# A change to a kernel

A Trainium2 kernel in raw Bass. Each change is traced through the code before it is run; then its result is given, and at the end why.

## The inputs

From the reference program:

~~~python
D_MODEL = 1024
BATCH = 1
SEQ = 512
DEPTH = 2
GRID_W = 64
CTX_LEN = 256
N_EVEN = (DEPTH + 1) // 2
N_ODD = DEPTH // 2
EPS = 1e-6
ROPE_BASE = 10000.0
RET_HEADS = 4
RET_DK = 128
RET_DV = 128
RET_CHUNK = 128
RET_QK = RET_HEADS * RET_DK
RET_VW = RET_HEADS * RET_DV
LRU_WIDTH = 512
LRU_BLOCKS = 8
LRU_BLOCK = LRU_WIDTH // LRU_BLOCKS
LRU_CONV = 4
LRU_C = 8.0
AB_SPLITS = (RET_QK, 2 * RET_QK, 2 * RET_QK + RET_VW, 2 * RET_QK + 2 * RET_VW,
             2 * RET_QK + 2 * RET_VW + LRU_WIDTH)
AB_IN = 2 * RET_QK + 2 * RET_VW + 2 * LRU_WIDTH
AB_MIX = RET_VW + LRU_WIDTH
MLA_HEADS = 16
MLA_NOPE = 64
MLA_ROPE = 32
MLA_V = 64
MLA_Q_RANK = 384
MLA_KV_RANK = 256
MLA_IN = MLA_Q_RANK + MLA_KV_RANK + MLA_ROPE
MLA_Q_BLOCK = 128
MLA_SCALE = (MLA_NOPE + MLA_ROPE) ** -0.5
MOE_GROUPS = 4
MOE_PER_GROUP = 8
MOE_EXPERTS = MOE_GROUPS * MOE_PER_GROUP
MOE_TOPK = 2
MOE_HIDDEN = 512
MOE_BLOCK = 128
kernel_name = 'hybrid_retention_rglru_mla_hmoe_dit'
~~~

The reference program's inputs, by name, type and shape:

~~~text
x: float32 [1, 512, 1024]
c: float32 [1, 1024]
ctx: float32 [1, 256, 1024]
c_ctx: float32 [1024]
ada_w: float32 [2, 1024, 6144]
ada_b: float32 [2, 6144]
norm_g: float32 [2, 2, 1024]
ab_w_in: float32 [1, 1024, 3072]
ab_w_out: float32 [1, 1024, 1024]
ret_decay_logit: float32 [1, 2, 4]
lru_conv_w: float32 [1, 4, 512]
lru_conv_b: float32 [1, 512]
lru_gate_w: float32 [1, 2, 2, 8, 64, 64]
lru_gate_b: float32 [1, 2, 2, 512]
lru_lambda: float32 [1, 2, 512]
mla_w_in: float32 [1, 1024, 672]
mla_q_norm_g: float32 [1, 384]
mla_kv_norm_g: float32 [1, 256]
mla_w_uq: float32 [1, 384, 1536]
mla_w_ukv: float32 [1, 256, 2048]
mla_w_out: float32 [1, 1024, 1024]
moe_group_w: float32 [2, 1024, 4]
moe_group_b: float32 [2, 4]
moe_expert_w: float32 [2, 1024, 32]
moe_expert_b: float32 [2, 32]
moe_w_gate: float32 [2, 32, 1024, 512]
moe_w_up: float32 [2, 32, 1024, 512]
moe_w_down: float32 [2, 32, 512, 1024]
final_norm_g: float32 [1024]
~~~

## The kernel

This version passes the check below. Parts that the changes do not touch are left out, as marked.

~~~python
import math
from contextlib import ExitStack
import numpy as np
import concourse.bass as bass
from concourse import mybir
F32 = mybir.dt.float32
I32 = mybir.dt.int32
ALU = mybir.AluOpType
ACT = mybir.ActivationFunctionType
AX = mybir.AxisListType.X
P = 128
DM = 1024
SEQ = 512
CTX = 256
TOK = CTX + SEQ
# ... lines 16 to 22 left out
RH, RD = 4, 128
# ... lines 24 to 29 left out
AH, NOPE, ROPE, VD = 16, 64, 32, 64
# ... lines 31 to 60 left out
    def ps(self, name, shape, dt=F32):
        return self.stack.enter_context(self.nc.psum_tensor(f"{self.tag}_{name}", shape, dt))
# ... lines 63 to 68 left out
    V = nc.vector
# ... lines 70 to 75 left out
def constants(nc, c):
    with Scope(nc, "const") as s:
# ... lines 78 to 80 left out
        def _(pool):
            nc.gpsimd.memset(c.ident[:], 0.0).then_inc(zeroed, 1)
            nc.gpsimd.memset(c.ones[:], 1.0).then_inc(zeroed, 1)
            pool.wait_ge(zeroed, 2)
            nc.gpsimd.affine_select(out=c.ident[:], in_=c.ident[:], compare_op=ALU.not_equal, fill=1.0,
# ... lines 86 to 125 left out
class NormModulate(RowNorm):
    def __init__(self, nc, c, a, s, layer, sub, t0, x_ready, h_out=None, sb=None, hT_free=None,
# ... lines 128 to 136 left out
        self.tp = [s.ps(f"ntp{i}", [P, 4, P]) for i in range(2 * pairs)]
# ... lines 138 to 186 left out
        V = self.nc.vector
# ... lines 188 to 210 left out
    def bank(self, t, half):
        return self.tp[2 * (t % self.pairs) + half]
    def transpose(self, pe, t):
        pe.wait_ge(self.h_done, t + 1)
        for half in range(2):
            if t >= self.pairs:
                pe.wait_ge(self.ev_dve if half else self.ev_act, t - self.pairs + 1)
            for j in range(4):
                k = 4 * half + j
                last = self.nc.tensor.transpose(self.bank(t, half)[:, j, :], self.h[:, t % self.HB, k * P:(k + 1) * P],
                                                self.c.ident[:])
            last.then_inc(self.tr_done, 1)
    def first_half(self, act, t):
# ... lines 224 to 226 left out
        self.nc.scalar.copy(self.c.hT[:, 0:4, t * P:(t + 1) * P], self.bank(t, 0)[:]).then_inc(self.ev_act, 1)
    def second_half(self, eng, t, copy=None):
# ... lines 229 to 231 left out
        (copy or self.nc.vector.tensor_copy)(self.c.hT[:, 4:8, t * P:(t + 1) * P], self.bank(t, 1)[:]).then_inc(self.ev_dve, 1)
# ... lines 233 to 247 left out
def ab_project(nc, c, a, k, hT, rows, u, yT, space):
    with Scope(nc, "abp") as s:
        S = 2
# ... lines 251 to 254 left out
        NC = NW + LT
        NB = NC + 4 * LT
# ... lines 257 to 265 left out
        RI = s.sb("ri", [P, 4 * TOK])
        R, I = ([RI[:, (2 * n + i) * TOK:(2 * n + i + 1) * TOK] for i in range(2)] for n in range(2))
# ... lines 268 to 294 left out
        ps = [s.ps(f"ps{i}", [P, 512]) for i in range(RB)]
# ... lines 296 to 330 left out
        def channels_out(copy, i):
            b, (ct, o, n) = groups[i]
            at = (U_LAT if o else U_CTX) if b == 4 else o
            return copy((u if b == 4 else yT)[:, ct, at:at + n], ps[i % RB][:, 0:n])
# ... lines 335 to 435 left out
        def _(pe):
# ... lines 437 to 441 left out
            def x_transposes(t):
                pe.wait_ge(scaled, t + 1)
                for half in range(2):
                    if t >= 2:
                        pe.wait_ge(tr_dve if half else tr_act, t - 1)
                    for j in range(4):
                        kk = 4 * half + j
                        last = nc.tensor.transpose(xps[2 * (t % 2) + half][:, j * P:(j + 1) * P],
                                                   xn[t % 2][:, kk * P:(kk + 1) * P], c.ident[:])
# ... lines 451 to 453 left out
            nc.tensor.transpose(laid_cols, laid[:], c.ident[0:NL, 0:NL]).then_inc(laid_tr, 1)
# ... lines 455 to 461 left out
            for n in range(4):
                last = nc.tensor.transpose(mod_cols[:, n, :], bias0[:, n * P:(n + 1) * P], c.ident[:])
# ... lines 464 to 506 left out
        def _(act):
# ... lines 508 to 527 left out
            for t in range(NT):
                act.wait_ge(tr, 2 * t + 1)
                nc.scalar.copy(hT[:, 0:4, t * P:(t + 1) * P],
# ... lines 531 to 539 left out
            for i in range(C):
# ... lines 541 to 545 left out
                channels_out(nc.scalar.copy, i).then_inc(ev_act, 1)
            act.wait_ge(cols_set, 3)
            act.wait_ge(n4_done, 1)
            def row_groups(lo, hi):
                for i in range(C + lo, C + hi):
# ... lines 551 to 554 left out
                    else:
                        nc.scalar.copy(rows[:, b, t, :], ps[i % RB][:]).then_inc(ev_act, 1)
            for j, (d, ct) in enumerate(UNITS):
# ... lines 558 to 561 left out
                for g in range(2):
                    for e, (o, m) in enumerate(PARTS):
                        for half in range(2):
                            at = (half + g) % 2 * LB
                            nc.scalar.activation((R, I)[g][j % 2][half * LB:(half + 1) * LB, o:o + m],
# ... lines 567 to 569 left out
                nc.scalar.activation(R[j % 2], R[j % 2], ACT.Tanh, scale=n4[:, d * LT + ct:d * LT + ct + 1]).then_inc(th, 1)
# ... lines 571 to 577 left out
        def _(dve):
# ... lines 579 to 590 left out
            turned = laid_cols[:, NC:NB].rearrange("p (d g c) -> p d g c", d=2, g=2)[:, :, 1, :]
            for half in range(2):
                V.tensor_copy(inputs[half * LB:(half + 1) * LB], turned[(1 - half) * LB:(2 - half) * LB]).then_inc(cols_set, 1)
# ... lines 594 to 642 left out
            for j, (d, ct) in enumerate(UNITS):
                if j in out_before:
                    ada_out(out_before[j])
                r_, i_ = R[j % 2], I[j % 2]
# ... lines 647 to 701 left out
        V = nc.vector
# ... lines 703 to 720 left out
        link(V.scalar_tensor_tensor(out=k.sp[:], in0=acc[:], scalar=2.0, in1=z[:], op0=ALU.mult, op1=ALU.add))
# ... lines 722 to 741 left out
def retention(nc, c, a, k, rows, qT, kT, w, w_ready, gate, gate_ready, ms):
    ORDER = (list(range(NT)), list(range(CT))[::-1] + list(range(CT, NT))[::-1])
    with Scope(nc, "ret") as s:
# ... lines 745 to 752 left out
        (trq, trk, evq, evk, vz_done, u_done, st_done, sc, sc_ev, o_done, o_ev, qx_done,
         chain, squared, tail) = (s.sem(n) for n in (
             "trq", "trk", "evq", "evk", "vz_done", "u_done", "st_done", "sc",
             "sc_ev", "o_done", "o_ev", "qx_done", "chain", "squared", "tail"))
# ... lines 757 to 777 left out
        def _(pe):
            def transposes(t):
                for x, ps, ev, tr in ((q_t, tq, evq, trq), (k_t, tk, evk, trk)):
                    if t >= 1:
                        pe.wait_ge(ev, t)
                    for h in range(RH):
                        last = nc.tensor.transpose(ps[:, h, :], x[:, t, h * RD:(h + 1) * RD], c.ident[:])
# ... lines 785 to 808 left out
            for t in range(NT):
# ... lines 810 to 820 left out
                last.then_inc(o_done, 1)
        @block.scalar
        def _(act):
            for t in range(NT):
                act.wait_ge(trq, t + 1)
                nc.scalar.copy(qT[:, :, t * P:(t + 1) * P], tq[:]).then_inc(evq, 1)
                act.wait_ge(trk, t + 1)
                nc.scalar.copy(kT[:, :, t * P:(t + 1) * P], tk[:]).then_inc(evk, 1)
            nc.scalar.activation(rows[:, 3], rows[:, 3], ACT.Silu).then_inc(tail, 1)
            for t in range(NT):
                act.wait_ge(o_done, t + 1)
                nc.scalar.copy(rows[:, 0, t, :].rearrange("p (h e) -> p h e", h=RH), op[t % 2][:]).then_inc(o_ev, 1)
        @block.vector
        def _(dve):
# ... lines 835 to 852 left out
            for t in range(NT):
                if t >= 2:
                    dve.wait_ge(o_done, t - 1)
# ... lines 856 to 863 left out
def ab_output(nc, c, a, gate, rows, yT, w, w_ready, ms, ew):
    with Scope(nc, "abo") as s:
# ... lines 866 to 870 left out
        tp = [s.ps(f"tp{i}", [P, RH, P]) for i in range(2)]
        ps = [s.ps(f"ps{i}", [P, 512]) for i in range(4)]
        chain, root_done, r_done, tr, tr_ev, mm, x_done = (
            s.sem(n) for n in ("chain", "root_done", "r_done", "tr", "tr_ev", "mm", "x_done"))
        logits = tp[0][:].rearrange("p h n -> p (h n)")[:, 0:NT * ROUTES].rearrange("p (t n) -> p t n", t=NT)
# ... lines 876 to 889 left out
        def _(act):
            act.wait_ge(norm.eps_set, 1)
            nc.scalar.activation(root[:], ms[:], ACT.Sqrt, scale=1.0 / RD, bias=norm.eps[:]).then_inc(root_done, 1)
            for t in range(NT):
                act.wait_ge(tr, t + 1)
                nc.scalar.copy(rT[:, :, t * P:(t + 1) * P], tp[t % 2][:]).then_inc(tr_ev, 1)
# ... lines 896 to 928 left out
        def _(pe):
            for t in range(NT):
# ... lines 931 to 933 left out
                for h in range(RH):
                    last = nc.tensor.transpose(tp[t % 2][:, h, :], ret[:, t, h * RD:(h + 1) * RD], c.ident[:])
# ... lines 936 to 959 left out
    for half in range(2):
# ... lines 961 to 987 left out
def mla_inputs(nc, c, a, hT, k):
# ... lines 989 to 992 left out
    with Scope(nc, "mlain") as s:
        w, wq, wkv, q = k.w_in, k.wq, k.wkv, k.q
        take = carve(k.QT[:].rearrange("p h n -> p (h n)"))
# ... lines 996 to 1004 left out
        ps = [s.ps(f"ps{i}", [P, 512]) for i in range(RB)]
        tp = [s.ps(f"tp{i}", [P, 4, P]) for i in range(2)]
# ... lines 1007 to 1020 left out
        def copy_out(eng_copy, eng_scale, i, kind, x, b):
# ... lines 1022 to 1030 left out
            return [eng_scale(k.QT[:, x + (AH // 2 if kind == "qr" else 0), :], bank[:])]
# ... lines 1032 to 1041 left out
        def _(pe):
            wv = wkv[:].rearrange("p k (h two n) -> p k h two n", two=2, n=VD)
            def group(i):
# ... lines 1045 to 1066 left out
                else:
                    pe.wait_ge(rot, L)
                    for t in range(L):
                        if kind == "qr":
                            last = nc.tensor.transpose(bank[:, t * P:(t + 1) * P], k.qr[:, t, x * P:(x + 1) * P], c.ident[:])
                        else:
                            for e in range(2):
                                h = 2 * x + e
                                last = nc.tensor.matmul(bank[NOPE * e:NOPE * (e + 1), t * P:(t + 1) * P],
                                                           q[:, t, h * QD:h * QD + NOPE], c.ident[:], start=True, stop=True)
                last.then_inc(mm, 1)
            def turned(n, columns):
                pe.wait_ge(rows_done, n + 1)
                if n >= 2:
                    pe.wait_ge(tr_ev, n - 1)
                for j, col in enumerate(columns):
                    last = nc.tensor.transpose(tp[n % 2][0:col.shape[1], j, :], col, c.ident[:])
                last.then_inc(tr, 1)
            for i in range(IN_END):
                group(i)
            for t in range(NT):
                turned(t, [k.kv[:, t, j * P:(j + 1) * P] for j in range(KVR // P)] + [k.kr[:, t, :]])
# ... lines 1089 to 1092 left out
            for t in range(L):
                turned(NT + t, [p[:, t, j * P:(j + 1) * P] for j in range(QR // P)])
# ... lines 1095 to 1098 left out
        def _(act):
            def evict(i):
                act.wait_ge(mm, i + 1)
                copies = copy_out(nc.scalar.copy, lambda o, x: nc.scalar.mul(o, x, MLA_SCALE), i, *groups[i])
# ... lines 1103 to 1121 left out
            roots(NK, NK + L, QR)
            for i in range(IN_END, len(groups), 2):
                evict(i)
        @block.vector
        def _(dve):
            link = Chain(dve, chain)
            V = nc.vector
            def evict(i):
                dve.wait_ge(mm, i + 1)
                copies = copy_out(V.tensor_copy, lambda o, x: V.tensor_scalar(o, x, MLA_SCALE, None, ALU.mult),
                                  i, *groups[i])
                copies[-1].then_inc(evs[1], 1)
            def inverse(n, lo, hi, width):
                cols = slice(lo, hi)
                dve.wait_ge(root_done, n)
                rms_rows(V, link, rstd[:, cols], root[:, cols], ms[:, cols], tmp[:, cols], width)
            def rotate(x1, x2, co, si, ta, tb, o1, o2, spread=lambda x: x):
                link(V.tensor_tensor(ta, x1, si, ALU.mult))
                link(V.tensor_tensor(tb, x2, si, ALU.mult))
                link(V.tensor_tensor(x1, x1, co, ALU.mult))
                link(V.tensor_tensor(x2, x2, co, ALU.mult))
                link(V.tensor_tensor(o1, spread(x1), spread(tb), ALU.subtract))
                return V.tensor_tensor(o2, spread(x2), spread(ta), ALU.add)
            def rows_kv(t):
                V.tensor_scalar(k.kv[:, t, :], k.kv[:, t, :], rstd[:, t:t + 1], None,
                                ALU.mult).then_inc(rows_done, 1)
            V.memset(eps[:], EPS).then_inc(set_, 1)
            dve.wait_ge(g_ready, 48)
            turns = k.kr[:, CT:NT, :].rearrange("p t (r n) -> p t r n", r=4)
            x1, x2 = (turns[:, :, :, i * (ROPE // 2):(i + 1) * (ROPE // 2)] for i in range(2))
            co, si = (cs[:, i, :, None, :].to_broadcast([P, L, 4, ROPE // 2]) for i in range(2))
            link(rotate(x1, x2, co, si, ka, kb, x1, x2))
            inverse(1, 0, NK, KVR)
            for t in range(NT):
                rows_kv(t)
            for i in range(1, IN_END, 2):
                evict(i)
            for t in range(NT):
                dve.wait_ge(tr, t + 1)
                V.tensor_tensor(k.ckT[:, :, t * P:(t + 1) * P], tp[t % 2][:, 0:KVR // P, :],
                                g[:, QR // P:, None].to_broadcast([P, KVR // P, P]), ALU.mult)
                V.tensor_copy(k.krT[:, t * P:(t + 1) * P], tp[t % 2][:, KVR // P, :]).then_inc(tr_ev, 1)
            inverse(2, NK, NK + L, QR)
            for t in range(L):
                V.tensor_scalar(p[:, t, :], p[:, t, :], rstd[:, NK + t:NK + t + 1], None,
                                ALU.mult).then_inc(rows_done, 1)
            for i in range(IN_END + 1, V_END, 2):
                evict(i)
            for t in range(L):
                dve.wait_ge(tr, NT + t + 1)
                V.tensor_tensor(k.cqT[:, :, t * P:(t + 1) * P], tp[(NT + t) % 2][:, 0:QR // P, :],
                                g[:, 0:QR // P, None].to_broadcast([P, QR // P, P]), ALU.mult).then_inc(tr_ev, 1)
            for i in range(V_END + 1, len(groups), 2):
                evict(i)
                if i + 1 == Q_END:
                    evicted(dve, Q_END - 1)
                    evicted(dve, Q_END - 2)
                    for t in range(L):
                        x = q[:, t, :].rearrange("p (h n) -> p h n", n=QD)
                        x1, x2 = x[:, :, NOPE:NOPE + ROPE // 2], x[:, :, NOPE + ROPE // 2:]
                        co, si = (cs[:, j, t, None, :].to_broadcast([P, AH, ROPE // 2]) for j in range(2))
                        twice = k.qr[:, t, :].rearrange("p (h r n) -> p h r n", h=AH, r=2)
                        o1, o2 = (twice[:, :, :, i * (ROPE // 2):(i + 1) * (ROPE // 2)] for i in range(2))
                        rotate(x1, x2, co, si, ta, tb, o1, o2,
                               lambda v: v[:, :, None, :].to_broadcast([P, AH, 2, ROPE // 2])).then_inc(rot, 1)
                        dve.wait_ge(rot, t + 1)
def attention(nc, c, a, k):
    L = NT - CT
    H = AH // 2
    GROUPS = [(j, half) for j in range(AH // 2) for half in range(2)]
    UNITS = [(2 * j + e, 2 * half + t) for j, half in GROUPS for t in range(2) for e in range(2)]
    N, M = len(UNITS), len(GROUPS)
    R = 4
    QN = 2 * P
    KEYS = (1, 2, 2, 1)
    with Scope(nc, "att") as s:
        space = [k.cqT[:].rearrange("p a b -> p (a b)"), k.ckT[:].rearrange("p a b -> p (a b)")]
        pr = [space[i // 2][:, (i % 2) * TOK:(i % 2 + 1) * TOK] for i in range(R)]
        flat = c.hT[:].rearrange("p k n -> p (k n)")
        pT = [flat[:, i * 2 * NT * QN:(i + 1) * 2 * NT * QN].rearrange("p (e k q) -> p e k q", e=2, k=NT) for i in range(2)]
# ... lines 1202 to 1215 stand in the diff
            load_gates(sp, c, k.gate, k.gate_ready, 1, 0, 1)
            sp.wait_ge(k.gate_ready, 16)
        @block.tensor
        def _(pe):
            def scores(p):
                h, t = UNITS[2 * p]
                j, tile = h // 2, slice(t * P, (t + 1) * P)
                if p >= 1:
                    pe.wait_ge(ex, 2 * p)
                for b in range(2):
                    keys = slice(b * HALF, (b + 1) * HALF)
                    for e in range(2):
                        rows = slice(NOPE * e, NOPE * (e + 1))
                        nc.tensor.matmul(sc[e][:, b, 0:HALF], k.QT[rows, j, tile], k.KT[rows, j, keys], start=True, stop=False)
                for e in range(2):
                    for b in range(2):
                        keys = slice(b * HALF, (b + 1) * HALF)
                        rows = slice(NOPE * e + ROPE * b, NOPE * e + ROPE * (b + 1))
                        last = nc.tensor.matmul(sc[e][:, b, 0:HALF], k.QT[rows, H + j, tile], k.krT[rows, keys],
                                                start=False, stop=True)
                    last.then_inc(sc_done, 1)
            def values(g, lo, hi):
                j, half = GROUPS[g]
# ... lines 1239 to 1250 stand in the diff
            scores(0)
            for n in range(N):
# ... lines 1253 to 1264 stand in the diff
                    values(n // 4 - 1, sum(KEYS[:u]), sum(KEYS[:u + 1]))
            values(M - 1, 0, NT)
        @block.scalar
        def _(act):
            def evict(n):
# ... lines 1270 to 1280 stand in the diff
                    act.wait_ge(tr, 2 * (n - R) + 2)
                nc.scalar.activation(pr[n % R].rearrange("p (b m) -> p b m", b=2), sc[n % 2][:, :, 0:HALF], ACT.Exp, bias=nmax[:, n % R:n % R + 1],
                                     accum_out=tot[:, n % R:n % R + 1]).then_inc(ex, 1)
            for n in range(0, N, 2):
                if n >= 2:
                    evict(n - 2)
                exponent(n)
                exponent(n + 1)
                if n >= 2:
                    evict(n - 1)
                if n >= 8 and n % 4 == 0:
                    output(n // 4 - 2)
            evict(N - 2)
            evict(N - 1)
            output(M - 2)
            output(M - 1)
        @block.vector
        def _(dve):
            V = nc.vector
            def maximum(n):
                dve.wait_ge(sc_done, n + 1)
                if n >= R:
                    dve.wait_ge(ex, n - R + 1)
                V.tensor_reduce(nmax[:, n % R:n % R + 1], sc[n % 2][:, :, 0:HALF], mybir.AxisListType.XY,
                                ALU.max, negate=True).then_inc(mx, 1)
            def scale(n):
                i = slice(n % R, n % R + 1)
                dve.wait_ge(ex, n + 1)
                V.reciprocal(inv[:, i], tot[:, i]).then_inc(inv_done, 1)
                dve.wait_ge(inv_done, n + 1)
                V.tensor_scalar(pr[n % R], pr[n % R], inv[:, i], None, ALU.mult).then_inc(scaled, 1)
            def evict(n):
# ... lines 1313 to 1324 stand in the diff
                scale(n + 1)
            evict(N - 2)
            evict(N - 1)
def mla_output(nc, c, a, k, ew):
    L = NT - CT
    with Scope(nc, "mlao") as s:
        w = k.wo
        oT = k.QT[:, 0:KD, :]
        tmp = [k.cqT[:, i, :] for i in range(2)]
        ps = [s.ps(f"ps{i}", [P, 512]) for i in range(4)]
        mm, x_done, chain = (s.sem(n) for n in ("mm", "x_done", "chain"))
        logits = s.ps("logits", [P, L, ROUTES])[:]
        spare = carve(k.QT[:, AH // 2:].rearrange("p h n -> p (h n)"))
        norm = NormModulate(nc, c, a, s, 1, 1, CT, lambda eng, t: eng.wait_ge(x_done, 2 * t + 2), c.h_rows,
                            lambda name, shape: spare(name, shape) if name in ("nmb", "nh") else s.sb(name, shape),
                            logits=logits)
        block = s.block()
        @block.sync
        def _(sp):
            norm.load(sp)
            norm.load_router(sp)
            ew.load_early(sp)
            norm.store(sp)
        @block.tensor
        def _(pe):
            pe.wait_ge(k.wo_ready, 16)
            for n in range(2 * L):
                t, half = divmod(n, 2)
                if n >= 4:
                    pe.wait_ge(x_done, n - 3)
                for j in range(KD):
                    last = nc.tensor.matmul(ps[n % 4][:], oT[:, j, t * P:(t + 1) * P], w[:, j, half * 512:(half + 1) * 512],
                                            start=(j == 0), stop=(j == KD - 1))
                last.then_inc(mm, 1)
                if half and t >= 1:
                    norm.transpose(pe, t - 1)
                if half and t >= 2:
                    norm.logits(pe, t - 2)
            norm.logits(pe, L - 2)
            norm.transpose(pe, L - 1)
            norm.logits(pe, L - 1)
        @block.scalar
        def _(act):
            for t in range(L):
                norm.square(act, t)
                if t >= 1:
                    norm.first_half(act, t - 1)
            norm.first_half(act, L - 1)
        @block.vector
        def _(dve):
            link = Chain(dve, chain)
            norm.prepare(dve)
            for t in range(L):
                if t >= 1:
                    norm.scale(dve, link, t - 1)
                add_gated(nc, dve, link, c, k.gate, t, CT, ps, tmp, mm, x_done)
                if t >= 1:
                    norm.second_half(dve, t - 1)
            norm.scale(dve, link, L - 1)
            norm.second_half(dve, L - 1)
            norm.logits_out(dve)
        @block.gpsimd
        def _(pool):
            for t in range(L):
                norm.shift(pool, t)
def mla_buffers(s):
    k = Box()
    k.held = Scope(s.nc, "mlakv").__enter__()
    k.KT = k.held.sb("KT", [P, AH // 2, TOK], side="right")
    k.krT = k.held.sb("krT", [P, TOK], side="right")
    k.cqT = s.sb("cqT", [P, QR // P, SEQ])
    k.ckT = s.sb("ckT", [P, KVR // P, TOK])
    k.V = k.held.sb("V", [P, NT, AH * VD], side="right")
    IN = QR + KVR + ROPE
    k.w_in = k.V[:].rearrange("p t n -> p (t n)")[:, 0:KD * IN].rearrange("p (k n) -> p k n", k=KD)
    k.kv = k.cqT[:].rearrange("p c n -> p (c n)").rearrange("p (t n) -> p t n", t=NT)
    k.kr = s.sb("kr", [P, NT, 4 * ROPE])
    k.w_in_ready = s.sem("w_in_ready")
    return k
def load_w_in(sp, a, k):
    sp.dma_start(k.w_in, a["mla_w_in"][0].rearrange("(k p) n -> p k n", p=P)).then_inc(k.w_in_ready, 16)
def mla_layer(nc, c, a, k):
    L = NT - CT
    with Scope(nc, "mlak") as s:
# ... lines 1409 to 1411 left out
        k.QT = s.sb("QT", [P, AH, L * P])
        with Scope(nc, "mlaw") as s1:
            k.wq = s1.sb("wq", [P, QR // P, AH * (NOPE + ROPE)])
            k.wkv = s1.sb("wkv", [P, KVR // P, AH * (NOPE + VD)])
# ... lines 1416 to 1427 left out
def routing(nc, c, layer, t0, r, s, take, take_low, banks):
# ... lines 1429 to 1431 left out
    NB = E + OVB
# ... lines 1433 to 1437 left out
    both = take("both", [P, T, E])
# ... lines 1439 to 1471 left out
    def tensor(pe):
        def turn_over(n):
            for _ in range(n):
                nc.tensor.matmul(banks[3], c.ident[:], c.X[:, NT - 1, 0:banks[3].shape[1]], start=True, stop=True)
# ... lines 1476 to 1490 left out
        V = nc.vector
# ... lines 1492 to 1505 left out
        link(V.scalar_tensor_tensor(out=e8[3], in0=e8[1], scalar=-1e30, in1=e8[0], op0=ALU.mult, op1=ALU.add))
# ... lines 1507 to 1530 left out
        link(V.scalar_tensor_tensor(out=starts, in0=starts, scalar=float(E - 1), in1=ioE,
                                    op0=ALU.add, op1=ALU.subtract))
        of_expert(starts, start)
        link(V.scalar_tensor_tensor(out=blk, in0=nb, scalar=0.0, in1=start, op0=ALU.is_gt, op1=ALU.mult))
# ... lines 1535 to 1542 left out
        link(V.scalar_tensor_tensor(out=row, in0=nb, scalar=-float(CAP), in1=pos, op0=ALU.mult, op1=ALU.add))
# ... lines 1544 to 1547 left out
        link(V.scalar_tensor_tensor(out=r.slot[:, 0:2 * T], in0=blk, scalar=float(CAP), in1=row,
                                    op0=ALU.mult, op1=ALU.add))
# ... lines 1550 to 1560 left out
class ExpertWeights:
    def __init__(self, nc, a, layer, early):
# ... lines 1563 to 1567 left out
        self.place(early)
    def place(self, pieces):
        for kind, q in pieces:
            shape = [P, HT_N, DM] if kind == "d" else [P, KD, HID]
            self.buf[kind, q] = self.scope.sb(f"w{kind}{q}", shape, side="right")
    def place_rest(self):
        self.rest = [(kind, q) for q in range(SLOTS) for kind in "gud" if (kind, q) not in self.early]
        self.place(self.rest)
# ... lines 1576 to 1594 left out
def further_blocks(nc, c, a, layer, t0, r, s, buf, before):
# ... lines 1596 to 1632 left out
    def tensor(pe):
        num = asked(pe)
        with pe.If(num > 0):
            with pe.Fori(0, OVB) as b:
                with pe.If(b < num):
                    pe.wait_ge(x_ready, b * 16 + 16)
                    for k in range(KD):
                        last = nc.tensor.transpose(xps[k // 4][:, k % 4, :], xg[:, k * P:(k + 1) * P], c.ident[:])
# ... lines 1641 to 1649 left out
                    for k in range(HT_N):
                        last = nc.tensor.transpose(hps[:, k, :], h[:, k * P:(k + 1) * P], c.ident[:])
# ... lines 1652 to 1686 left out
def experts(nc, c, a, layer, t0, r, w):
    with Scope(nc, f"exp{layer}") as s:
        S = len(w.g)
# ... lines 1690 to 1817 left out
        def _(pe):
            route.tensor(pe)
            pe.wait_ge(route.listed, 1)
            def x_transposes(n, q, i):
# ... lines 1822 to 1824 left out
                for k in range(KD):
                    last = nc.tensor.transpose(xps[k // 4][:, k % 4, :], x_by[q][:, k, :], c.ident[:])
# ... lines 1827 to 1850 left out
            def h_transposes(n, rows):
                pe.wait_ge(h_done, n + 2)
                pe.wait_ge(ht_done, n + 1)
                def work(rows):
                    at = 0 if rows == P else H
                    if rows == Q:
                        for k in range(2):
                            last = nc.tensor.transpose(hps[:, k, 0:H], h_by[H:P, 0, k, :], c.ident[H:P, H:P])
                    else:
                        for k in range(HT_N):
                            last = nc.tensor.transpose(hps[:, k, 0:rows], h_by[at:at + rows, k // 2, k % 2, :],
                                                       c.ident[at:at + rows, at:at + rows])
# ... lines 1863 to 1900 left out
        def _(act):
# ... lines 1902 to 1906 left out
            def x_copy(n, q):
                act.wait_ge(xtr, n + 1)
                nc.scalar.copy(xT[:, 0:4, :], xps[0][:]).then_inc(xt_act, 1)
# ... lines 1910 to 1919 left out
            def rows_out(n, q, i, count):
# ... lines 1921 to 1924 left out
                def work(rows):
                    act.wait_ge(d_used, n + 1)
                    act.wait_ge(y_free[q], i * 16 + 16)
                    if rows == Q:
                        nc.scalar.copy(y[q][0:Q, 0:HC], yps[0][0:Q, 0:HC])
                        nc.scalar.copy(y[q][0:Q, HC:2 * HC], yps[0][Q:2 * Q, 0:HC]).then_inc(y_act, 1)
                    else:
                        nc.scalar.copy(y[q][0:rows, 0:512], yps[0][0:rows, :]).then_inc(y_act, 1)
# ... lines 1933 to 1952 left out
        def _(dve):
# ... lines 1954 to 1974 left out
            def turned(n, rows):
                def work(rows):
                    dve.wait_ge(htr, n + 1)
                    if rows == Q:
                        nc.vector.tensor_copy(hT.rearrange("p (a b) r -> p b a r", b=2)[:, :, :, 0:Q],
                                              hps[:, 0:2, 0:H].rearrange("p b (a r) -> p b a r", a=2)).then_inc(ht_done, 1)
                    else:
                        nc.vector.tensor_copy(hT[:, :, 0:rows], hps[:, :, 0:rows]).then_inc(ht_done, 1)
                sized(dve, rows, work)
# ... lines 1984 to 1994 left out
            def first(rows):
                hidden(0, rows)
                x_copy(1, 1)
                turned(0, rows)
            def turn(n, q, i, qb, ib, rows, before, follow=True):
# ... lines 2000 to 2003 left out
                turned(n, rows)
# ... lines 2005 to 2007 left out
def combine(nc, c, a, layer, t0, r, prefetch=None):
    T = NT - t0
    with Scope(nc, f"comb{layer}") as s:
# ... lines 2011 to 2044 left out
        def _(act):
# ... lines 2046 to 2048 left out
            for t in range(T + 2):
# ... lines 2050 to 2054 left out
                if t >= 2:
                    norm.first_half(act, t - 2)
                    norm.second_half(act, t - 2, nc.scalar.copy)
# ... lines 2058 to 2085 left out
def combine_into_mla(nc, c, a, r, m):
    T = NT
    layer = 0
    with Scope(nc, f"comb{layer}") as s:
# ... lines 2090 to 2097 left out
        tp = [s.ps(f"tp{i}", [P, 4, P]) for i in range(4)]
# ... lines 2099 to 2117 left out
        def _(pool):
            link = Chain(pool, pchain)
            def turned(t):
                col = slice(t, t + 1)
                rstd, ms, tmp = norm.rstd[:, col], norm.ms[:, col], norm.tmp[:, col]
                pool.wait_ge(inverted, t + 1)
                link(nc.gpsimd.tensor_scalar(ms, ms, 1.0 / DM, EPS, ALU.mult, ALU.add))
                link(nc.gpsimd.tensor_tensor(tmp, rstd, rstd, ALU.mult))
                link(nc.gpsimd.tensor_tensor(tmp, tmp, ms, ALU.mult))
                link(nc.gpsimd.tensor_scalar(tmp, tmp, -0.5, 1.5, ALU.mult, ALU.add))
                link(nc.gpsimd.tensor_tensor(rstd, rstd, tmp, ALU.mult))
                if t >= 2:
                    pool.wait_ge(tr, 2 * (t - 2) + 2)
                nc.gpsimd.tensor_scalar(turn[t % 2][:], c.ident[:], rstd, None, ALU.mult).then_inc(scaled, 1)
            for t in range(T):
# ... lines 2133 to 2138 left out
                if t >= YB:
                    turned(t - YB)
            for t in range(T - YB, T):
                turned(t)
        @block.scalar
        def _(act):
# ... lines 2145 to 2150 left out
            def evict(t):
                st = 1 if t < CT else 0
                act.wait_ge(tr, 2 * t + 1)
                for kk in range(4):
                    last = nc.scalar.activation(c.hT[:, kk, t * P:(t + 1) * P], tp[2 * (t % 2)][:, kk, :], ACT.Identity,
                                                scale=cols[:, 2 * st + 1, kk:kk + 1], bias=cols[:, 2 * st, kk:kk + 1])
                last.then_inc(ev_act, 1)
            def latents(t):
                act.wait_ge(kv_done, t + 1)
                nc.scalar.copy(m.kv[:, t, :], kps[t % KB][:, 0:KVR])
                nc.scalar.copy(m.kr[:, t, :].rearrange("p (r n) -> p r n", r=4),
# ... lines 2162 to 2180 left out
        def _(dve):
# ... lines 2182 to 2188 left out
            def evict(t):
                st = 1 if t < CT else 0
                dve.wait_ge(tr, 2 * t + 2)
                for kk in range(4, KD):
                    last = V.tensor_scalar(c.hT[:, kk, t * P:(t + 1) * P], tp[2 * (t % 2) + 1][:, kk - 4, :],
# ... lines 2194 to 2224 left out
        def _(pe):
            pe.wait_ge(laid_ready, 48)
            nc.tensor.transpose(cps[:].rearrange("p a k -> p (a k)"), laid[:], c.ident[0:5 * KD, 0:5 * KD]).then_inc(cols_tr, 1)
# ... lines 2228 to 2238 left out
            for t in range(T):
                pe.wait_ge(scaled, t + 1)
                for half in range(2):
                    if t >= 2:
                        pe.wait_ge(ev_dve if half else ev_act, t - 1)
                    for j in range(4):
                        kk = 4 * half + j
                        last = nc.tensor.matmul(tp[2 * (t % 2) + half][:, j, :], c.X[:, t, kk * P:(kk + 1) * P], turn[t % 2][:],
# ... lines 2247 to 2267 left out
class FinalNorm(RowNorm):
    def __init__(self, nc, c, a, s, t0, x_ready):
        super().__init__(nc, c, a, s, t0, x_ready, s.sb)
        self.o = s.sb("o", [P, self.T, DM])
        self.o_done, self.stored = s.sem("o_done"), s.sem("stored")
# ... lines 2273 to 2275 left out
    def store(self, sp):
        for t in range(self.T):
            sp.wait_ge(self.o_done, t + 1)
# ... lines 2279 to 2283 left out
    def scale(self, dve, link, t):
        self.inverse(dve, link, t)
        self.nc.vector.scalar_tensor_tensor(out=self.o[:, t, :], in0=self.c.X[:, self.t0 + t, :],
                                            scalar=self.rstd[:, t:t + 1], in1=self.g[:],
                                            op0=ALU.mult, op1=ALU.mult).then_inc(self.o_done, 1)
# ... lines 2289 to 2291 left out
    def second_half(self, eng, t, copy):
        pass
def backbone(nc, a, out):
# ... lines 2295 to 2300 left out
    with Scope(nc, "all") as s:
# ... lines 2302 to 2304 left out
        c.ident, c.ones, c.before = (s.sb(n, [P, P]) for n in ("ident", "ones", "before"))
# ... lines 2306 to 2337 left out
        both = np.stack([np.cos(ang), np.sin(ang)]).astype(np.float32)
# ... lines 2339 to 2355 left out
~~~

## The check

Each version is built for the chip and then run in the instruction-level simulator with its race detector on. The run must end, and the outputs must be finite and agree with the reference within bounds. A version can fail by a data race, a semaphore race, a deadlock, NaN or inf, wrong values, a read of memory that it has not written, or a refusal by the build. The simulator fills memory that was never written with NaN and refuses most reads of bytes that still belong to an earlier tile.

## Change 1, to the kernel above

~~~diff
--- before.py
+++ after.py
@@ -1202,14 +1202,17 @@
         nmax, tot, inv = (s.sb(n, [P, R]) for n in ("nmax", "tot", "inv"))
         sc = [s.ps(f"sc{i}", [P, 2, 512]) for i in range(2)]
         HALF = TOK // 2
-        tp = [s.ps(f"tp{i}", [P, 3, P]) for i in range(2)]
-        pv = [s.ps(f"pv{i}", [P, 512]) for i in range(2)]
+        tp = [s.ps(f"tp{i}", [P, 512]) for i in range(3)]
+        values_out = s.ps("pv", [P, 2, QN])
+        pv = [values_out[:, i, :] for i in range(2)]
         sc_done, mx, ex, inv_done, scaled, tr, ev_a, ev_d, pv_done, o_done = (
             s.sem(n) for n in ("sc_done", "mx", "ex", "inv_done", "scaled", "tr", "ev_a", "ev_d", "pv_done", "o_done"))
         block = s.block()
         def place(n):
             h, t = UNITS[n]
             return pT[n // 4 % 2][:, h % 2, :, (t % 2) * P:(t % 2 + 1) * P]
+        def turned(n, b):
+            return tp[b + b * (n % 2)][:, 0:3 * P].rearrange("p (i m) -> p i m", m=P)
         @block.sync
         def _(sp):
             sp.dma_start(k.wo[:], a["mla_w_out"][0].rearrange("(k p) n -> p k n", p=P)).then_inc(k.wo_ready, 16)
@@ -1239,12 +1242,12 @@
                 if lo == 0:
                     pe.wait_ge(ev_a, 4 * g + 4)
                     pe.wait_ge(ev_d, 4 * g + 4)
-                    if g >= 2:
-                        pe.wait_ge(o_done, g - 1)
+                    if g >= 1:
+                        pe.wait_ge(o_done, g)
                 for kt in range(lo, hi):
                     for e in range(2):
                         h = 2 * j + e
-                        last = nc.tensor.matmul(pv[g % 2][VD * e:VD * (e + 1), 0:QN], k.V[:, kt, h * VD:(h + 1) * VD],
+                        last = nc.tensor.matmul(pv[g % 2][VD * e:VD * (e + 1), :], k.V[:, kt, h * VD:(h + 1) * VD],
                                                 pT[g % 2][:, e, kt, :], start=(kt == 0), stop=(kt == NT - 1))
                 if hi == NT:
                     last.then_inc(pv_done, 1)
@@ -1253,12 +1256,12 @@
                 if n % 2 == 0 and n + 2 < N:
                     scores(n // 2 + 1)
                 pe.wait_ge(scaled, n + 1)
-                for b, ev in ((0, ev_a), (1, ev_d)):
-                    if n >= 1:
-                        pe.wait_ge(ev, n)
+                for b, ev, behind in ((0, ev_a, 1), (1, ev_d, 2)):
+                    if n >= behind:
+                        pe.wait_ge(ev, n - behind + 1)
                     for i in range(3):
                         kt = 3 * b + i
-                        last = nc.tensor.transpose(tp[b][:, i, :], pr[n % R][:, kt * P:(kt + 1) * P], c.ident[:])
+                        last = nc.tensor.transpose(turned(n, b)[:, i, :], pr[n % R][:, kt * P:(kt + 1) * P], c.ident[:])
                     last.then_inc(tr, 1)
                 if n >= 4:
                     u = n % 4
@@ -1270,11 +1273,11 @@
                 if n >= 8 and n % 4 == 0:
                     act.wait_ge(pv_done, n // 4 - 1)
                 act.wait_ge(tr, 2 * n + 1)
-                nc.scalar.copy(place(n)[:, 0:3, :], tp[0][:]).then_inc(ev_a, 1)
+                nc.scalar.copy(place(n)[:, 0:3, :], turned(n, 0)).then_inc(ev_a, 1)
             def output(g):
                 j, half = GROUPS[g]
                 act.wait_ge(pv_done, g + 1)
-                nc.scalar.copy(k.QT[:, j, half * QN:(half + 1) * QN], pv[g % 2][:, 0:QN]).then_inc(o_done, 1)
+                nc.scalar.copy(k.QT[:, j, half * QN:(half + 1) * QN], pv[g % 2]).then_inc(o_done, 1)
             def exponent(n):
                 act.wait_ge(mx, n + 1)
                 if n >= R:
@@ -1313,12 +1316,12 @@
                 if n >= 8 and n % 4 == 0:
                     dve.wait_ge(pv_done, n // 4 - 1)
                 dve.wait_ge(tr, 2 * n + 2)
-                V.tensor_copy(place(n)[:, 3:6, :], tp[1][:]).then_inc(ev_d, 1)
+                V.tensor_copy(place(n)[:, 3:6, :], turned(n, 1)).then_inc(ev_d, 1)
             for n in range(0, N, 2):
                 maximum(n)
+                maximum(n + 1)
                 if n >= 2:
                     evict(n - 2)
-                maximum(n + 1)
                 scale(n)
                 if n >= 2:
                     evict(n - 1)
~~~

### Trace

1. Hunks in diff order.
 - Allocation: `tp` goes from two [P, 3, P] tiles to three [P, 512] tiles. `pv` goes from two [P, 512] tiles to two views of one [P, 2, QN] tile. A new `turned(n, b)` selects and shapes a `tp` view.
 - `values`: the `o_done` wait becomes `g >= 1`, value `g` (was `g >= 2`, value `g - 1`). The output slice loses `0:QN`.
 - Transposes on the tensor queue: b=0 keeps a lag of one on `ev_a`; b=1 gets a lag of two on `ev_d`. The destination is `turned(n, b)`.
 - Scalar `evict` and `output`: sources become `turned(n, 0)` and `pv[g % 2]`.
 - Vector `evict`: source becomes `turned(n, 1)`. `maximum(n + 1)` moves ahead of `evict(n - 2)`.

2. PSUM space. `sc` is two tiles of 2 x 512 fp32, 4096 B each, so 4 banks. `tp` is 3 x 2048 B, 3 banks. `values_out` is 2 x 256 x 4 = 2048 B, 1 bank. The total is 8 of 8, as before (4 + 2 + 2). Every tile is a whole number of banks, so no tile shares a bank with another.

3. Shapes. `tp[...][:, 0:3 * P].rearrange("p (i m) -> p i m", m=P)` has 384 columns, giving [128, 3, 128]. `place(n)[:, 0:3, :]` and `[:, 3:6, :]` are [128, 3, 128]. The transpose output `turned(n, b)[:, i, :]` is 128 contiguous fp32 columns inside one bank. `pv[g % 2][VD * e:VD * (e + 1), :]` is 64 x 256, as before. Columns 384 to 511 of `tp` are never written, and no line reads them. Both evicting engines may read PSUM, so the operands remain legal.

4. Does `turned` give each transpose a free bank? The index `b + b * (n % 2)` is 0 for b=0, and 1 or 2 for b=1. For b=0 the wait is `ev_a >= n`, so evict(n-1) on the scalar engine has read `tp[0]`; n=0 needs no wait. For b=1, n=0 writes `tp[1]` and n=1 writes `tp[2]`, neither with a previous reader. n=2 writes `tp[1]` and waits `ev_d >= 1`, which is evict(0). n=3 waits `ev_d >= 2`, which is evict(1) of `tp[2]`. n=63 waits 62, evict(61), which has the same parity. The buffer being read at that time, evict(n-1), is the other bank, so the tensor write and vector read are in different banks.

5. Do the readers see the right turn? `tr` rises by two per n, b=0 first. Scalar waits `2 * n + 1` and vector waits `2 * n + 2`. All increments come from the tensor engine, whose matmuls complete in program order according to the Trainium skill's TensorE page. The counts are unchanged, and the reader's `turned(n, 1)` uses the same n as the writer. The `pr` reuse wait `tr >= 2 * (n - R) + 2` still covers both halves.

6. Does the shorter `ev_d` wait release something else it guarded? The destination `pT` is guarded in vector `evict` by `pv_done >= n // 4 - 1`. The reader `values(g)` waits `ev_d >= 4 * g + 4`, all four units of group g, explicitly. Neither depended on the transposes' wait.

7. The shared `pv` bank holds two hazards: bank collision and accumulate bits. The PSUM page of the Trainium skill says a tensor write and a scalar read of one bank and quadrant at once is an error, even at disjoint columns. So values(g) must not overlap output(g-1). `if g >= 1: pe.wait_ge(o_done, g)` requires outputs 0 to g-1 complete before the first matmul of g, since scalar issues outputs in ascending g. In the other direction, output(g) waits `pv_done >= g + 1`, incremented by the last matmul of g, and values(g+1) then waits `o_done >= g + 1`. Write and read phases alternate strictly on this bank.

8. Accumulate bits: `start=(kt == 0)` clears the whole bank on the quadrants written. Within a group, e=0 covers partitions 0-63 and e=1 covers 64-127, separate quadrants, so e=1's start leaves e=0's sum alone. Group g+1's start occurs after group g has ended and been read. No open group is disturbed.

9. Can the tighter `o_done` wait deadlock? N = 64, M = 16. values(g, lo=0) is issued in tensor trip n = 4(g+1), after transposes n. It needs output(g-1), which scalar runs at the end of its trip n (`output(n // 4 - 2)`).
 - Middle trip, g=1, n=8: output(0) needs `pv_done >= 1`. values(0) ends at tensor trip 7 (u=3), already past.
 - Before it, scalar trip 8 runs evict(6), exponent(8), exponent(9), evict(7). The scores of pair 4 were issued in tensor trip 6, and evict(7) needs transposes 7. All precede the wait.
 - The first group, g=0, has no wait.
 - Last: the loop's outputs run to n=60, output(13). values(14) at n=60 waits `o_done >= 14`, met by it. values(15) after the loop waits 15. Scalar then runs evict(62), evict(63), output(14); output(14) needs `pv_done >= 15`, given by values(14) at trip 63. Then output(15) follows values(15).
 No cycle exists.

10. The moved `maximum(n + 1)`. It now waits `sc_done >= n + 2` before evict(n-2). Could those scores depend on evict(n-2)? scores(n/2) is issued at the head of tensor trip n-2, needing `ex >= n`, which rests on maxima from vector trip n-2. Reaching it requires transposes n-3: `scaled >= n - 2` (vector trip n-4), `ev_d >= n - 4` (evict(n-5), vector trip n-4) and `ev_a >= n - 3` (scalar evict(n-4), first in scalar trip n-2). No item lies in vector trip n. For n=0, scores(0) precedes the loop. For n=62, scores(31) is issued at trip 60. `maximum(n)` already needed the same scores call, so at most its second half adds time.

11. Do the moved reads race? maximum(n+1) reads `sc[1]` while exponent(n) may read `sc[0]`: separate tiles, two banks each. The slot `nmax[(n+1) % R]` is guarded by `ex >= n + 1 - R + 1`. The next write of `sc` waits `ex >= 2 * p`, and each exponent waited `mx`, so the vector read is ordered too.

12. Remaining progress check for vector trip n: evict(n-2) needs transposes n-2, then scale(n) lets tensor trip n turn. Transposes n with b=1 need evict(n-2), already issued ahead of scale(n) for even n, and in the previous trip for odd n. For evict(8) in trip 10, `pv_done >= 1` comes from tensor trip 7. No wait points forward.

13. Weighing. No fault was found in space, shape, order or progress. The riskiest new access is the tensor write of values(g) into the bank that output(g-1) reads; `pe.wait_ge(o_done, g)` closes it, and step 9 shows that wait can always be met. The forecast is a pass.

Verdict before the run: it passes the check (chance of passing: 93 in 100).

### Result

The version passed the check. It also gave the right result on a Trainium2 chip.

## Why change 1 passed

A near version failed with a data race:

~~~text
PsumBankConflict: PSUM bank conflict (core 0): PE WRITE(att_pv) and the earlier Activation READ(att_pv) both use PSUM bank 7, partitions 0-31, and nothing orders them: the earlier instruction is Activation instruction #480 and engine PE is only synchronized with Activation instructions through #479.
Prior Instruction I-7840 : ACT TensorCopy wait:S[att_pv_done]>=1 out=[dt.float32@mlak_QT_set:[[8192, 128], [1, 256]]] in=[dt.float32@att_pv_set:[[512, 128], [1, 256]]]  update:S[att_o_done]++1
[cut]
~~~

From that version to this one:

~~~diff
--- before.py
+++ after.py
@@ -1243,6 +1243,6 @@
                     pe.wait_ge(ev_a, 4 * g + 4)
                     pe.wait_ge(ev_d, 4 * g + 4)
-                    if g >= 2:
-                        pe.wait_ge(o_done, g - 1)
+                    if g >= 1:
+                        pe.wait_ge(o_done, g)
                 for kt in range(lo, hi):
                     for e in range(2):
~~~

The easiest place to break is the bank that both groups now share. `values_out = s.ps("pv", [P, 2, QN])` holds 2 × 256 fp32, 2048 B, exactly one bank. `values(g)` therefore writes the bank from which `output(g - 1)` copies, although their columns differ. The PSUM page of the Trainium skill gives the rule: two engines on one bank and quadrant collide even at disjoint columns.

`if g >= 1: pe.wait_ge(o_done, g)` keeps them apart, since count `g` means outputs 0 to g-1 are complete. In the other direction, `output` waits `pv_done >= g + 1`.

The near version kept `pe.wait_ge(o_done, g - 1)` under `g >= 2`. Its message names the Activation read waiting `att_pv_done>=1`, which is `output(0)`, and PE is synchronized only through #479, one short of #480. The PE write is likely the first matmul of `values(1)`: its `ev_a >= 8` reaches `evict(7)`, which scalar issues just before `output(0)`. In the kernel before the change, two [P, 512] `pv` tiles gave each parity its own bank, so waiting for `output(g - 2)` sufficed.

The stricter wait does not deadlock: `output(g - 1)` needs `pv_done >= g`, which `values(g - 1)` supplies before `values(g)` is issued.

The trace in hindsight. The forecast was right, and step 7 decided it: one bank, collision at disjoint columns, closed by `o_done >= g`. Step 9 closed the deadlock question. The near run's message confirms the hazard in step 7.

Step 12 has false words: evict(n-2) comes "in the previous trip for odd n". For n = 9, evict(7) is `evict(n - 1)` of vector trip 8, the same trip that runs scale(9), between scale(8) and scale(9). It still precedes scale(n), so the conclusion stands.

The pass settles the ordering of the moved `maximum(n + 1)` for the checker; the chip run gave the right result as well.

To carry over. When two PSUM buffers used in alternation are merged into one bank and share its quadrants, recount the wait before each tensor write: it must cover the other half's last read by another engine, then check that the stricter wait can still be met.
